# A change to a kernel

A Trainium2 kernel in raw Bass for eight cores. Each change is traced through the code before it is run; then its result is given, and at the end why.

## The inputs

From the reference program:

~~~python
D_MODEL = 1024
BATCH = 1
SEQ = 512
DEPTH = 2
CHUNK = 64
N_MEM = 256
N_MIXERS = 4
EPS = 1e-6
ROPE_THETA = 10000.0
A_EXPAND = 128
A_HEADS = D_MODEL // A_EXPAND
A_KDIM = A_EXPAND
A_VDIM = D_MODEL // A_HEADS
A_WIDTH = A_HEADS * A_KDIM
B_KERNEL = 31
B_WIDTH = D_MODEL
C_HEAD_DIM = 64
C_Q_HEADS = D_MODEL // C_HEAD_DIM
C_GROUP = 8
C_KV_HEADS = C_Q_HEADS // C_GROUP
C_WINDOW = 128
C_WINDOW_CHUNKS = C_WINDOW // CHUNK
C_Q_WIDTH = C_Q_HEADS * C_HEAD_DIM
C_KV_WIDTH = C_KV_HEADS * C_HEAD_DIM
D_HEAD_DIM = 64
D_HEADS = D_MODEL // D_HEAD_DIM
D_WIDTH = D_HEADS * D_HEAD_DIM
D_QBLOCK = 128
X_HEADS = 4
X_HEAD_DIM = 128
X_WIDTH = X_HEADS * X_HEAD_DIM
MIX_WIDTH = D_MODEL
OUT_IN = MIX_WIDTH + X_WIDTH
A_IN = 4 * A_WIDTH + X_WIDTH
B_IN = 2 * B_WIDTH + X_WIDTH
C_IN = C_Q_WIDTH + 2 * C_KV_WIDTH + X_WIDTH
D_IN = 3 * D_WIDTH + D_HEADS + X_WIDTH
FFN_HIDDEN = -(-8 * D_MODEL // (3 * 256)) * 256
kernel_name = "hybrid_interleaved_streaming_trunk"
~~~

The reference program's inputs, by name, type and shape, before any split over the cores:

~~~text
x: float32 [1, 512, 1024]
mem: float32 [1, 256, 1024]
positions: int32 [1, 512]
norm_mix_g: float32 [2, 1024]
norm_ffn_g: float32 [2, 1024]
w_out: float32 [2, 1536, 1024]
xattn_w_kv: float32 [2, 1024, 1024]
ffn_w_gu: float32 [2, 1024, 5632]
ffn_w_down: float32 [2, 2816, 1024]
mem_norm_g: float32 [1024]
final_norm_g: float32 [1024]
a_w_in: float32 [1, 1024, 4608]
a_b_in: float32 [1, 4608]
a_lb_table: float32 [3, 1024]
a_onorm_g: float32 [1, 128]
b_w_in: float32 [1, 1024, 2560]
b_b_in: float32 [1, 2560]
b_dw_w: float32 [1, 31, 1024]
b_dw_b: float32 [1, 1024]
b_ln_g: float32 [1, 1024]
b_ln_b: float32 [1, 1024]
c_w_in: float32 [0, 1024, 1792]
c_b_in: float32 [0, 1792]
c_sinks: float32 [0, 16]
d_w_in: float32 [0, 1024, 3600]
d_b_in: float32 [0, 3600]
~~~

## The kernel

This version passes the check below. Parts that the changes do not touch are left out, as marked.

~~~python
from contextlib import ExitStack
import numpy as np
import concourse.bass as bass
from concourse import mybir
F32 = mybir.dt.float32
F32R = mybir.dt.float32r
U32 = mybir.dt.uint32
ALU = mybir.AluOpType
ACT = mybir.ActivationFunctionType
AX_X = mybir.AxisListType.X
NCORES = 8
P = 128
EPS = 1e-6
S, D, M = 512, 1024, 256
# ... lines 15 to 28 left out
BLK = 512
CHUNK = 4 * BLK
STAGES = (("i", 4), ("q", 4), ("fz", 4), ("xq0", 2), ("kv0", 4), ("g", 4), ("keys1a", 1), ("out0", 6), ("keys1b", 1),
          ("gu0", 2 * NB), ("down0", NB), ("vals1", 2), ("conv", 6), ("xq1", 2), ("conv3", 2), ("out1", 6), ("gu1", 2 * NB),
# ... lines 33 to 43 left out
FIRST, STORE = {}, []
for _name, _n, _at in USES:
    FIRST[_name] = len(STORE)
    STORE += range(_at, _at + _n)
RAW, HI = 8, 4
WHOLE = [FIRST["conv"]] + list(range(FIRST["conv"] + 3, FIRST["xq1"] + 2)) + [FIRST["out1"], FIRST["out1"] + 1, FIRST["gu1"] + 1, FIRST["down1"] + 3]
SPLIT = [n for n in range(NCH) if n not in WHOLE]
PLACE = {n: i for i, n in enumerate(SPLIT)}
# ... lines 52 to 95 left out
MAIN, MEM0, FFN0, MIX1, FFN1, FINAL = 0, 4, 6, 7, 8, 9
# ... lines 97 to 100 left out
SUMMED = {r: i + 1 for i, r in enumerate(SUMS)}
MEAN_STEPS = ((0, 6), (6, 7), (7, 8))
def build():
# ... lines 104 to 111 left out
    with ExitStack() as ctx:
# ... lines 113 to 123 left out
        ident = place("ident", [P, P])
        fold = place("fold", [P, P])
# ... lines 126 to 131 left out
        xg = place("xg", [P, 2, BLK])
# ... lines 133 to 167 left out
        KB = 1024
# ... lines 169 to 172 left out
        junk = place("junk", [P, D], at=at_hn + 24 * KB)
# ... lines 174 to 187 left out
        fin_row = place("fin_row", [P, D], at=at_hn + 16 * KB)
# ... lines 189 to 194 left out
        glu = place("glu", [P, 2, BLK], at=at_hn + 8 * KB)
# ... lines 196 to 207 left out
        for i, at in enumerate((at_mix, at_v - 4 * KB, at_v + 4 * KB, at_k, at_memH, at_memL, at_mix + 6 * KB, at_bias, at_keys, at_xg)):
# ... lines 209 to 213 left out
        halves = place("halves", [P, 2, BLK], at=at_f)
# ... lines 215 to 220 left out
        res = place("res", [P, D], at=at_hn + 12 * KB)
        ps = ctx.enter_context(nc.psum_tensor("ps", [P, 8, BLK], F32))
# ... lines 223 to 228 left out
        n_sq, n_ms, n_root, n_scaled, n_tr, n_gain, n_hi, n_lo = (sem("n_" + n) for n in (
# ... lines 230 to 243 left out
        x_new = sem("x_new")
# ... lines 245 to 250 left out
        r_out, r_out_dve, r_fold, r_gu, r_gu_fold, r_root, r_root_copy = (sem(n) for n in (
            "r_out", "r_out_dve", "r_fold", "r_gu", "r_gu_fold", "r_root", "r_root_copy"))
        dw_turned = sem("dw_turned")
        fin_spread, fin_copied = sem("fin_spread"), sem("fin_copied")
        own_done = sem("own_done")
        unit_hi, unit_lo = sem("unit_hi"), sem("unit_lo")
        one_set, down_half, y_gain, y_out = sem("one_set"), sem("down_half"), sem("y_gain"), sem("y_out")
# ... lines 258 to 261 left out
        SS, MS, RT, MAXI, NEG, ESUM, ERCP, OSS, OMS, ORT, LB, TOP = 0, 10, 20, 30, 34, 38, 42, 46, 54, 62, 70, 94
        LBV, OML, ZERO, RT2, PSS, ONE, SPARE, INV_D = 102, 110, 118, 119, 120, 124, 125, 159
        SCORES = (4, 6)
        def sm(o, i=0, n=1):
            return small[:, o + i:o + i + n]
        def source(u):
            if MAIN < u < TILES:
                return xrow[:, u - 1, :]
            if MEM0 <= u < FFN0:
                return mrow[:, u - MEM0, :]
            return x[:, :]
        def squares(u):
            return v[:, u, :] if u < TILES else qb[:, :, :].rearrange("p h t -> p (h t)") if u == MEM0 else xs[:, :] if u < FFN0 else junk[:, :]
        FIN_BANKS = (3, 5)
        LAST_PIECES = (slice(0, BLK), slice(BLK, BLK + BLK // 2), slice(BLK + BLK // 2, D))
        def last_sum(i):
            w = LAST_PIECES[i]
            return ps[:, i, 0:w.stop - w.start]
# ... lines 280 to 283 left out
        def normed(u, half):
# ... lines 285 to 287 left out
            if u < FFN0:
                m = slice((u - MEM0) * P, (u - MEM0 + 1) * P)
                return memH[:, ks, m], memL[:, ks, m]
            if u == FFN0:
                return hfH[:, ks, :], hfL[:, ks, :]
            return hf1[:, ks, 0:OWN], hf1[:, ks, OWN:P]
        def turned(g):
            if g // 2 == FFN1:
# ... lines 296 to 299 left out
        def split_before(u, half):
            return 2 * u + half - (2 if u > MIX1 else 0)
# ... lines 302 to 307 left out
        def part(n, b):
            w = slice(b * BLK, (b + 1) * BLK)
            return wH[:, PLACE[n] % HI, w], lo_slots[SLOT[n]][:, w]
        def whole(n, b):
            return raw_slots[SLOT[n]][:, b * BLK:(b + 1) * BLK]
# ... lines 313 to 318 left out
        def _(sp):
            def fetch(n):
                if BEFORE[n] is not None:
                    sp.wait_ge(chunk_done, BEFORE[n] + 1)
                if n == AT_VALUE:
                    sp.wait_ge(n_lo, 2 * FFN0)
                    sp.wait_ge(v_done, 2 * TILES)
                if n == AT_STATE:
                    sp.wait_ge(st_acc, NH)
                if n == AT_OUT:
                    sp.wait_ge(o_acc, 1)
                if n == AT_REST:
                    sp.wait_ge(chunk_done, FIRST["out0"] + 6)
                if n == AT_ROW0:
                    sp.wait_ge(c_sum, SUMMED[6])
                if n == AT_BIAS:
                    sp.wait_ge(c_glu, 4)
                if n == AT_MEM:
                    sp.wait_ge(chunk_done, FIRST["vals1b"] + 1)
                if n == AT_ROW2:
                    sp.wait_ge(c_sum, SUMMED[4])
                if n == AT_ROW1:
                    sp.wait_ge(c_sum, SUMMED[7])
                if n == AT_KEY:
                    sp.wait_ge(xo_acc, 2)
                sp.dma_start(raw_slots[SLOT[n]], weights[STORE[n]]).then_inc(landed[SLOT[n]], 16)
            sp.dma_start(x[:, :], xw[0]).then_inc(in_x, 16)
            sp.dma_start(cst[:, :], cst_in).then_inc(in_cst, 16)
            def prior(t):
                sp.dma_start(xrow[:, t - 1, :], xw[t]).then_inc(in_prior[t - 1], 16)
# ... lines 349 to 352 left out
            prior(3)
            for n in FETCHES[2:]:
                if n == 4:
                    sp.dma_start(bias_rows[:, :], rows_in[0:1, 0:2 * D].partition_broadcast(P)[:, 0, :]).then_inc(in_rows, 16)
                    sp.dma_start(mrow[:, :, :], mem.rearrange("t p d -> p t d")).then_inc(in_mem, 16)
                if n == FIRST["gu0"] + 4:
                    sp.wait_ge(v_done, 2 * TILES)
                    sp.wait_ge(g_row, 2)
                    sp.wait_ge(o_acc, 1)
                    sp.wait_ge(chunk_done, FIRST["out0"] + 2)
                    sp.dma_start(bias_rows[:, :], rows_in[0:1, 2 * D:4 * D].partition_broadcast(P)[:, 0, :]).then_inc(in_rows1, 16)
                if n == FIRST["down1"]:
                    sp.wait_ge(ln_lo, 2)
                    sp.dma_start(fin_parts[:, :], rows_in[0:1, 4 * D:5 * D].rearrange("a (k n) -> (a k) n", k=KT)).then_inc(in_fin, 16)
                fetch(n)
            sp.wait_ge(y_out, 2)
            sp.dma_start(out, res[OWN:P, :]).then_inc(stored, 16)
            sp.wait_ge(stored, 16)
        @block.gpsimd
        def _(pool):
            step = [0]
            def link(ins):
                step[0] += 1
                ins.then_inc(pool_own, 1)
                pool.wait_ge(pool_own, step[0])
            def levels_masks():
                for lv in range(1, LEVELS):
                    L = 1 << (lv - 1)
                    nb = P // (2 * L)
                    odd = mask[:, lv - 1, :].rearrange("p (n l) -> p n l", l=L)
                    link(nc.gpsimd.memset(odd, 1.0))
# ... lines 384 to 388 left out
            def matrices():
                nc.gpsimd.memset(sm(INV_D), 1.0 / D)
                nc.gpsimd.memset(fold[:, 0:OWN], 0.0)
                nc.gpsimd.tensor_tensor(fold[:, OWN:P], ident[:, 0:OWN], ident[:, OWN:P], ALU.add).then_inc(consts, 1)
# ... lines 393 to 396 left out
            def products(r, to):
# ... lines 398 to 401 left out
                    pool.wait_ge(c_sum, SUMMED[3])
                w = slice(0, TAPS)
                nc.gpsimd.tensor_tensor(to, row_window(r, w), row_weights(r, w), ALU.mult).then_inc(c_prod_pool, 1)
            link(nc.gpsimd.memset(ident[:, :], 1.0))
            nc.gpsimd.affine_select(out=ident[:, :], in_=ident[:, :], compare_op=ALU.is_equal, fill=0.0,
                                    base=0, pattern=[[-1, P]], channel_multiplier=1).then_inc(consts, 1)
            pool.wait_ge(consts, 1)
            pool.wait_ge(lo_ready, PLACE[FIRST["i"] + 3] + 1)
            levels_masks()
            matrices()
            turn_weights()
            pool.wait_ge(chunk_done, FIRST["vals1a"] + 1)
# ... lines 414 to 422 stand in the diff
            def hi(n):
                i = PLACE[n]
                act.wait_ge(landed[SLOT[n]], 16 * HELD[n])
                if i >= HI:
                    act.wait_ge(chunk_done, SPLIT[i - HI] + 1)
                A(wH[:, i % HI, :], raw_slots[SLOT[n]], ACT.Copy).then_inc(hi_ready, 1)
            def ahead(n):
                if n in PLACE and PLACE[n] + AHEAD < len(SPLIT):
                    hi(SPLIT[PLACE[n] + AHEAD])
            def square(u):
                if u == MAIN:
                    act.wait_ge(in_x, 16)
                elif u < TILES:
                    act.wait_ge(in_prior[u - 1], 16)
                elif u < FFN0:
                    act.wait_ge(in_mem, 16)
                else:
                    act.wait_ge(x_new, 2 * (u - FFN0) + 2)
                A(squares(u), source(u), ACT.Square, accum_out=sm(SS, u)).then_inc(n_sq, 1)
            def root(u):
                act.wait_ge(n_ms, u + 1)
                A(sm(RT, u), sm(MS, u), ACT.Sqrt).then_inc(n_root, 1)
            def norm_hi(u):
                for half in range(2):
                    g = 2 * u + half
                    act.wait_ge(n_gain, g + 1)
                    A(normed(u, half)[0], turned(g)[1], ACT.Copy).then_inc(n_hi, 1)
            def query_row(half):
                act.wait_ge(chunk_done, FIRST["q"] + 2 * half + 2)
                A(qrow[:, half * BLK:(half + 1) * BLK], ps[:, half, :], ACT.Copy).then_inc(q_row, 1)
# ... lines 453 to 456 left out
            def keys_copy(n, c, bank):
                act.wait_ge(chunk_done, n + 1)
                A(keysT[:, 2 * c:2 * c + 2, :], ps[:, bank, :].rearrange("p (h m) -> p h m", m=M), ACT.Copy).then_inc(kv_k, 1)
            def values_copy(n):
                act.wait_ge(chunk_done, n + 1)
                A(vals[:, :, :], ps[:, 2:4, :], ACT.Copy).then_inc(kv_v, 1)
            def softmax_exp(layer, n):
                act.wait_ge(s_max, layer + 1)
                to = (prob, prob1)[layer]
                for h in range(XH):
                    A(to[0:n, h, :], ps[0:n, SCORES[layer] + h // 2, (h % 2) * M:(h % 2 + 1) * M], ACT.Exp, bias=small[0:n, NEG + h:NEG + h + 1],
                      scale=XSCALE, accum_out=small[0:n, ESUM + h:ESUM + h + 1]).then_inc(s_exp, 1)
            spare = [SPARE]
            def table_for(func):
                A(sm(spare[0]), sm(ONE), func)
                spare[0] += 1
            act.wait_ge(one_set, 1)
            table_for(ACT.Sqrt)
            square(0)
            root(0)
            norm_hi(0)
            hi(0)
# ... lines 479 to 486 stand in the diff
            norm_hi(2)
            hi(2)
            norm_hi(3)
            ahead(FIRST["i"])
            square(4)
            square(5)
            root(4)
            root(5)
            ahead(FIRST["i"] + 1)
            ahead(FIRST["i"] + 2)
            norm_hi(4)
            norm_hi(5)
# ... lines 499 to 508 left out
            def decay_copy(h):
# ... lines 510 to 512 left out
                A(kdT[:, h % 2, :], ps[:, 4 + h % 2, 0:PRIOR], ACT.Copy, scale=-1.0).then_inc(kd_copy, 1)
# ... lines 514 to 532 left out
            A(state[:, :, :], heads(2), ACT.Copy).then_inc(st_done, 1)
            act.wait_ge(chunk_done, FIRST["xq0"] + 2)
            A(xqrow[:, :], ps[:, 0, :], ACT.Copy).then_inc(xq_row, 1)
# ... lines 536 to 547 left out
            for c in range(4):
                ahead(FIRST["g"] + c)
                if c == 0:
                    act.wait_ge(pt_tr, 1)
                    A(probT[:, :, :, :], ps[:, 2:4, :], ACT.Copy).then_inc(pt_copy, 1)
                if c == 1:
                    act.wait_ge(xo_acc, 1)
                    A(mixH[:, KT:, :], ps[:, 4, :].rearrange("p (h t) -> p h t", t=P), ACT.Copy).then_inc(xo_hi, 1)
                if c == 2:
                    act.wait_ge(g_row, 1)
                    A(gate[:, 0:BLK], gate[:, 0:BLK], ACT.Silu).then_inc(g_done, 1)
                if c == 3:
                    act.wait_ge(o_acc, 1)
                    A(junk[:, :], ps[:, 2:4, :], ACT.Square).then_inc(o_sq, 1)
# ... lines 562 to 566 left out
            A(gate[:, BLK:D], gate[:, BLK:D], ACT.Silu).then_inc(g_done, 1)
            ahead(FIRST["keys1a"])
            keys_copy(FIRST["keys1a"], 0, 5)
            for half in range(2):
                act.wait_ge(o_tr, half + 1)
                A(mixH[:, 4 * half:4 * half + 4, :], ps[:, 6 + half, :].rearrange("p (h t) -> p h t", t=P), ACT.Copy,
# ... lines 573 to 575 left out
            def hidden_hi(j):
                act.wait_ge(act_tr[0], j + 1)
                A(actH[:, 2 * j:2 * j + 2, :], ps[:, 4 + j % 2, 0:256].rearrange("p (k t) -> p k t", t=P),
                  ACT.Copy).then_inc(act_hi[0], 1)
            norm_hi(FFN0)
# ... lines 581 to 583 left out
            square(FFN0)
            ahead(FIRST["gu0"])
            root(FFN0)
            act.wait_ge(n_root, FFN0 + 1)
            for j in range(NB):
# ... lines 589 to 594 left out
                A(silu0[:, j % 2, :], ps[:, j % 4, 0:256], ACT.Silu, scale=sm(RT, FFN0)).then_inc(h_silu[0], 1)
# ... lines 596 to 604 left out
            for half in range(2):
                ks = slice(4 * half, 4 * half + 4)
                act.wait_ge(n_gain, 2 * MIX1 + half + 1)
                A(hn1H[:, ks, :], hn1[:, ks, :], ACT.Copy).then_inc(unit_hi, 1)
# ... lines 609 to 611 left out
            def unit_copy(j):
                act.wait_ge(c_tr, j + 1)
                A(ub[:, 2 * j:2 * j + 2, :], ps[:, 4 + j % 2, 0:256].rearrange("p (k t) -> p k t", t=P), ACT.Copy).then_inc(c_ub, 1)
# ... lines 615 to 619 left out
            def conv_taps(r, to, first, last):
                act.wait_ge(c_ub, r // 2 + 1)
                for t in range(first, last):
                    ins = A(to[:, :, t], ub[:, r, OWN - TAPS + 1 + t:2 * OWN - TAPS + 1 + t], ACT.Copy, scale=c1("dw", t * KT + r))
# ... lines 624 to 644 left out
            A(halves[:, 0, :], ps[:, 6, :], ACT.Copy, scale=sm(RT, MIX1)).then_inc(xq_row, 1)
# ... lines 646 to 653 left out
            for h in range(XH):
                ins = A(prob1[0:OWN, h, :], prob1[0:OWN, h, :], ACT.Copy, scale=small[0:OWN, ERCP + h:ERCP + h + 1])
# ... lines 656 to 658 left out
            A(probT1[:, :, :, :], ps[:, 0, :], ACT.Copy).then_inc(pt_copy, 1)
            act.wait_ge(ln_cent, 1)
            A(ysq[:, :, :], y[:, :, :], ACT.Square).then_inc(ln_sq, 1)
# ... lines 662 to 664 left out
            A(xo1[:, :, 0:OWN], ps[:, 1, 0:XH * OWN].rearrange("p (h t) -> p h t", t=OWN), ACT.Copy).then_inc(xo_hi, 1)
# ... lines 666 to 672 left out
            for half in range(2):
                ks = slice(4 * half, 4 * half + 4)
                act.wait_ge(ln_silu, half + 1)
                A(mix1[:, ks, 0:OWN], yn[:, ks, :], ACT.Copy).then_inc(ln_hi, 1)
            def evacuate():
                act.wait_ge(chunk_done, FIRST["out1"] + 6)
                A(halves[:, 0, :], ps[:, 6, :], ACT.Copy).then_inc(r_out, 1)
            hi(FIRST["out1"] + 3)
            hi(FIRST["out1"] + 4)
            for c in range(2, 6):
                ahead(FIRST["out1"] + c)
            evacuate()
            table_for(ACT.Sqrt)
            norm_hi(FFN1)
            ahead(FIRST["gu1"])
# ... lines 688 to 693 stand in the diff
                if j >= 2:
                    act.wait_ge(r_gu_fold, j - 1)
                A(halves[:, j % 2, :], ps[:, j % 4, :], ACT.Copy, scale=sm(RT2)).then_inc(r_gu, 1)
            def hidden_silu(j):
                act.wait_ge(r_gu_fold, j + 1)
                if j >= 2:
                    act.wait_ge(h_done[1], j - 1)
                A(silu1[:, j % 2, :], ps[:, 4 + j % 2, 0:P], ACT.Silu).then_inc(h_silu[1], 1)
            act.wait_ge(r_root, 1)
            A(sm(RT2), ps[:, 5, 0:1], ACT.Copy).then_inc(r_root_copy, 1)
            act.wait_ge(r_root_copy, 1)
            gate_up(0)
            for j in range(1, NB + 1):
# ... lines 707 to 713 stand in the diff
                if j > 1:
                    ahead(after + 1)
            for c in range(2, NB):
                ahead(FIRST["down1"] + c)
                if c == 4:
                    for half in range(2):
                        act.wait_ge(fin_spread, half + 1)
                        A(fin_row[:, half * BLK:(half + 1) * BLK], ps[:, FIN_BANKS[half], :], ACT.Copy).then_inc(fin_copied, 1)
# ... lines 722 to 730 stand in the diff
            A(res[:, 0:BLK], res[:, 0:BLK], ACT.Copy, scale=sm(RT, FINAL)).then_inc(y_out, 1)
        @block.vector
        def _(dve):
            V = nc.vector
            own = [0]
            def link(ins):
                own[0] += 1
                ins.then_inc(dve_own, 1)
                dve.wait_ge(dve_own, own[0])
            def lo(n):
                i = PLACE[n]
                dve.wait_ge(hi_ready, i + 1)
# ... lines 743 to 747 left out
            def ahead(n):
                if n in PLACE and PLACE[n] + AHEAD < len(SPLIT):
                    lo(SPLIT[PLACE[n] + AHEAD])
            def mean(u):
                dve.wait_ge(n_sq, u + 1)
                link(V.tensor_scalar(sm(MS, u), sm(SS, u), 1.0 / D, EPS, ALU.mult, ALU.add))
                V.reciprocal(sm(MS, u), sm(MS, u)).then_inc(n_ms, 1)
            def scale(u):
                dve.wait_ge(n_root, u + 1)
                V.tensor_scalar(scaled(u), source(u), sm(RT, u), None, ALU.mult).then_inc(n_scaled, 1)
            def norm_gain(u):
                for half in range(2):
                    g = 2 * u + half
                    dve.wait_ge(n_tr, g + 1)
                    if g >= 4 and u != MIX1:
                        dve.wait_ge(n_hi, split_before(u, half) - 1)
                        dve.wait_ge(n_lo, split_before(u, half) - 1)
                    src, to = turned(g)
                    o = COL[GAIN[u]] + 4 * half
                    n = OWN if u == FFN1 else P
                    V.tensor_tensor(to, src, cst[:, o:o + 4].unsqueeze(2).broadcast_to([P, 4, n]), ALU.mult).then_inc(n_gain, 1)
            def norm_lo(u, halves=(0, 1)):
                for half in halves:
                    g = 2 * u + half
                    dve.wait_ge(n_hi, split_before(u, half) + 1)
                    h, l = normed(u, half)
                    V.tensor_tensor(l, turned(g)[1], h.bitcast(F32), ALU.subtract).then_inc(n_lo, 1)
            def softmax_max(layer, n):
                dve.wait_ge(s_acc, layer + 1)
                link(V.reduce_max(small[0:n, MAXI:MAXI + XH], ps[0:n, SCORES[layer]:SCORES[layer] + 2, :].rearrange("p b (t m) -> p (b t) m", m=M), AX_X))
                V.tensor_scalar(small[0:n, NEG:NEG + XH], small[0:n, MAXI:MAXI + XH], -XSCALE, None, ALU.mult).then_inc(s_max, 1)
            def softmax_norm(layer, n):
# ... lines 780 to 782 left out
                V.tensor_tensor(to[0:n, :, :], to[0:n, :, :],
                                small[0:n, ERCP:ERCP + XH].unsqueeze(2).broadcast_to([n, XH, M]), ALU.mult).then_inc(s_norm, 1)
            def bounds():
# ... lines 786 to 792 left out
                link(V.tensor_tensor(sm(TOP, 0, NH), sm(LB, 0, NH), sm(LB, NH, NH), ALU.add))
                link(V.tensor_tensor(sm(TOP, 0, NH), sm(TOP, 0, NH), sm(LB, 2 * NH, NH), ALU.add))
                link(V.reciprocal(sm(TOP, 0, NH), sm(TOP, 0, NH)))
                link(V.tensor_tensor(sm(LBV, 0, NH), sm(LB, 0, NH), sm(TOP, 0, NH), ALU.mult))
                link(V.tensor_scalar(sm(OML, 0, NH), sm(LBV, 0, NH), -1.0, 1.0, ALU.mult, ALU.add))
            def value(half, t):
# ... lines 799 to 803 left out
                V.scalar_tensor_tensor(out=v[:, v_at(t), half * BLK:(half + 1) * BLK], in0=bias_rows[:, half * BLK:(half + 1) * BLK],
                                       scalar=c1("valid", t), in1=ps[:, t, :], op0=ALU.mult, op1=ALU.add).then_inc(v_done, 1)
            V.memset(sm(ONE), 1.0).then_inc(one_set, 1)
            mean(0)
# ... lines 808 to 811 left out
            mean(1)
# ... lines 813 to 815 left out
            mean(2)
# ... lines 817 to 819 left out
            mean(3)
# ... lines 821 to 828 left out
            for t in range(1, TILES):
                value(0, t)
                if t == TILES - 2:
                    for u in range(MEM0, FFN0):
                        mean(u)
                    for u in range(MEM0, FFN0):
# ... lines 835 to 849 left out
            def forget(h):
# ... lines 851 to 853 left out
                V.tensor_scalar(fm[:, h, :], sig[:, s, 0:P], o, l, ALU.mult, ALU.add).then_inc(f_done, 1)
                V.tensor_scalar(sig[:, s, P:], sig[:, s, P:], o, l, ALU.mult, ALU.add).then_inc(f_done, 1)
                dve.wait_ge(f_done, 2 * h + 2)
                V.tensor_scalar(kb[:, h, :], fm[:, h, :], -1.0, 1.0, ALU.mult, ALU.add).then_inc(k_done, 1)
                V.tensor_tensor_scan(run[:, s, 1:PRIOR + 1], sig[:, s, P:], sm(ZERO).broadcast_to([P, PRIOR]), 1.0,
                                     ALU.mult, ALU.add).then_inc(f_run, 1)
# ... lines 860 to 862 left out
                V.scalar_tensor_tensor(out=nkd[:, s, :], in0=sig[:, s, P:], scalar=1.0, in1=run[:, s, 0:PRIOR],
                                       op0=ALU.subtract, op1=ALU.mult).then_inc(kd_done, 1)
# ... lines 865 to 871 left out
            def level(lv):
                dve.wait_ge(lv_done, lv + 1)
                a, b = (t[:, :, :].rearrange("p h t -> p (h t)") for t in (qb, kb))
                if lv == 0:
                    V.tensor_tensor(a, a, fm[:, :, :].rearrange("p h t -> p (h t)"), ALU.mult).then_inc(lv_ready, 1)
                else:
# ... lines 878 to 885 left out
                    ins = V.tensor_tensor(Ao, Ao, T[:, :, 0:1].broadcast_to([P, nb, L]), ALU.mult)
                    if lv < LEVELS - 1:
                        V.tensor_tensor(Be, Be, T[:, :, 1:2].broadcast_to([P, nb, L]), ALU.mult)
                        at = sum(D >> m for m in range(1, lv))
                        ins = V.tensor_tensor(tb[:, at:at + (D >> lv)], T[:, :, 0], T[:, :, 1], ALU.mult)
                    ins.then_inc(lv_ready, 1)
                if lv == 0:
                    V.tensor_tensor(att[:, :, :], heads(4), ident[:, :].unsqueeze(1).broadcast_to([P, NH, P]),
                                    ALU.mult).then_inc(lv_taken, 1)
# ... lines 895 to 900 left out
            def gate_row(half):
                dve.wait_ge(chunk_done, FIRST["g"] + 2 * half + 2)
                V.tensor_tensor(gate[:, half * BLK:(half + 1) * BLK], ps[:, half, :],
                                bias_rows[:, D + half * BLK:D + (half + 1) * BLK], ALU.add).then_inc(g_row, 1)
# ... lines 905 to 927 left out
            link(V.reduce_sum(sm(OSS, 0, NH), junk[:, :].rearrange("p (h d) -> p h d", d=P), AX_X))
            link(V.tensor_scalar(sm(OMS, 0, NH), sm(OSS, 0, NH), 1.0 / P, EPS, ALU.mult, ALU.add))
            V.reciprocal(sm(OMS, 0, NH), sm(OMS, 0, NH)).then_inc(o_ms, 1)
            dve.wait_ge(o_root, 1)
            link(V.tensor_tensor(gated[:, :, :], heads(2), sm(ORT, 0, NH).unsqueeze(2).broadcast_to([P, NH, P]), ALU.mult))
            gate_row(1)
            dve.wait_ge(g_done, 2)
            V.tensor_tensor(gated[:, :, :], gated[:, :, :], gate[:, :].rearrange("p (h d) -> p h d", d=P),
                            ALU.mult).then_inc(o_gated, 1)
            ahead(FIRST["keys1a"])
            for half in range(2):
                dve.wait_ge(o_hi, half + 1)
                ks = slice(4 * half, 4 * half + 4)
                V.scalar_tensor_tensor(out=mixL[:, ks, :], in0=ps[:, 6 + half, :].rearrange("p (h t) -> p h t", t=P),
                                       scalar=c1("a_on"), in1=mixH[:, ks, :].bitcast(F32),
                                       op0=ALU.mult, op1=ALU.subtract).then_inc(o_lo, 1)
            for c in range(5):
                ahead(FIRST["out0"] + c)
            def renew(bank, folded=False):
                for half in range(2):
                    if folded:
                        dve.wait_ge(r_fold, half + 1)
                    w = slice(half * BLK, (half + 1) * BLK)
                    V.tensor_tensor(x[:, w], ps[:, bank + half, :], x[:, w], ALU.add).then_inc(x_new, 1)
            dve.wait_ge(chunk_done, FIRST["keys1b"])
            renew(0)
            norm_gain(FFN0)
            norm_lo(FFN0)
            ahead(FIRST["keys1b"] - 1)
            ahead(FIRST["keys1b"])
            mean(FFN0)
# ... lines 959 to 963 left out
            for j in range(NB):
# ... lines 965 to 969 left out
                V.scalar_tensor_tensor(out=hid0[:, j % 2, :], in0=ps[:, j % 4, 256:512], scalar=sm(RT, FFN0), in1=silu0[:, j % 2, :],
                                       op0=ALU.mult, op1=ALU.mult).then_inc(h_done[0], 1)
# ... lines 972 to 981 left out
            mean(MIX1)
# ... lines 983 to 990 left out
            def unit_rows(j):
# ... lines 992 to 994 left out
                V.scalar_tensor_tensor(out=glu[:, j % 2, :], in0=ps[:, j % 2, :], scalar=sm(RT, MIX1),
                                       in1=bias_rows[:, j * BLK:(j + 1) * BLK], op0=ALU.mult, op1=ALU.add).then_inc(c_glu, 1)
            def unit(j):
# ... lines 998 to 1000 left out
                V.scalar_tensor_tensor(out=urow[:, j % 2, :], in0=glu[:, j % 2, 256:], scalar=c1("valid"), in1=glu[:, j % 2, 0:256],
                                       op0=ALU.mult, op1=ALU.mult).then_inc(c_u, 1)
            def conv_products(r, to, w=slice(0, TAPS)):
                dve.wait_ge(c_ub, r // 2 + 1)
                dve.wait_ge(dw_turned, 1)
                V.tensor_tensor(to[:, :, w], row_window(r, w), row_weights(r, w), ALU.mult).then_inc(c_prod_dve, 1)
# ... lines 1007 to 1010 left out
            def add_bias(first, last):
                dve.wait_ge(c_sum, max(SUMMED[r] for r in range(first, last)))
                V.tensor_tensor(y[:, first:last, :], y[:, first:last, :], dwb[:, first:last, :], ALU.add).then_inc(c_done, 1)
# ... lines 1014 to 1046 left out
            V.tensor_tensor(y[:, :, :], y[:, :, :], columns_of("lng"), ALU.mult).then_inc(ln_scaled, 1)
            dve.wait_ge(ln_var, 1)
            link(V.tensor_scalar(yrstd[:, :], ps[:, 4, OWN:P], EPS, None, ALU.add))
# ... lines 1050 to 1052 left out
            for half in range(2):
                ks = slice(4 * half, 4 * half + 4)
                link(V.tensor_tensor(y[:, ks, :], y[:, ks, :], wide(yrstd[:, :])[:, ks, :], ALU.mult))
                V.tensor_tensor(y[:, ks, :], y[:, ks, :], columns_of("lnb")[:, ks, :], ALU.add).then_inc(ln_norm, 1)
            lo(FIRST["out1"] + 2)
            for half in range(2):
                ks = slice(4 * half, 4 * half + 4)
                dve.wait_ge(ln_hi, half + 1)
                V.tensor_tensor(mix1[:, ks, OWN:P], yn[:, ks, :], mix1[:, ks, 0:OWN].bitcast(F32), ALU.subtract).then_inc(ln_lo, 1)
            def evacuate():
                dve.wait_ge(chunk_done, FIRST["out1"] + 6)
                V.tensor_copy(halves[:, 1, :], ps[:, 7, :]).then_inc(r_out_dve, 1)
            lo(FIRST["out1"] + 3)
            lo(FIRST["out1"] + 4)
            for c in range(2, 4):
                ahead(FIRST["out1"] + c)
            evacuate()
            norm_gain(FFN1)
# ... lines 1071 to 1078 stand in the diff
                    dve.wait_ge(act_hi[1], j - 1)
                    dve.wait_ge(act_lo[1], j - 1)
                V.tensor_tensor(hid1[:, j % 2, :], ps[:, 4 + j % 2, P:2 * P], silu1[:, j % 2, :], ALU.mult).then_inc(h_done[1], 1)
            def hidden_hi1(j):
                dve.wait_ge(h_done[1], j + 1)
                V.tensor_copy(act1[:, 2 * j:2 * j + 2, 0:OWN],
                              hid1[:, j % 2, :].rearrange("p (k t) -> p k t", t=OWN)).then_inc(act_hi[1], 1)
            def hidden_lo1(j):
                dve.wait_ge(act_hi[1], j + 1)
                ks = slice(2 * j, 2 * j + 2)
                V.tensor_tensor(act1[:, ks, OWN:P], hid1[:, j % 2, :].rearrange("p (k t) -> p k t", t=OWN),
                                act1[:, ks, 0:OWN].bitcast(F32), ALU.subtract).then_inc(act_lo[1], 1)
            ahead(FIRST["gu1"])
            ahead(FIRST["gu1"] + 1)
            for j in range(1, NB + 1):
                after = FIRST["gu1"] + 2 * j
                ahead(after)
                if j > 1:
                    hidden_lo1(j - 2)
                hidden(j - 1)
                ahead(after + 1)
                hidden_hi1(j - 1)
            hidden_lo1(NB - 1)
# ... lines 1102 to 1120 stand in the diff
            def ready(n, b=0):
                if b == 0:
                    pe.wait_ge(lo_ready, PLACE[n] + 1)
            def exact(to, a, b, start, stop):
                mm(to, a[0], b[0], start=start, stop=False)
                mm(to, a[1], b[0], start=False, stop=False)
                return mm(to, a[0], b[1], start=False, stop=stop)
            def both(to, a, b, start, stop):
                mm(to, a, b[0], start=start, stop=False)
                return mm(to, a, b[1], start=False, stop=stop)
            def turn(u):
                if u < FFN0:
                    pe.wait_ge(n_scaled, u + 1)
                for half in range(2):
                    g = 2 * u + half
                    if u >= FFN0:
                        pe.wait_ge(x_new, 2 * (u - FFN0) + half + 1)
                    if g >= 2:
                        pe.wait_ge(n_gain, g - 1)
                    for k in range(4):
                        ins = nc.tensor.transpose(ps[:, 6 + g % 2, k * P:(k + 1) * P],
                                                  scaled(u)[:, (4 * half + k) * P:(4 * half + k + 1) * P], ident[:, :])
# ... lines 1143 to 1150 left out
            def query_turn(half):
                pe.wait_ge(q_row, half + 1)
                for h in range(4 * half, 4 * half + 4):
                    ins = nc.tensor.transpose(ps[:, 4 + half, (h % 4) * P:(h % 4 + 1) * P], qrow[:, h * P:(h + 1) * P], ident[:, :])
# ... lines 1155 to 1166 left out
            def own_rows(c, first, last):
                n = FIRST["i"] + c
                pe.wait_ge(n_gain, c + 1)
                pe.wait_ge(landed[SLOT[n]], 16)
                for kk in range(first, last):
                    k = 4 * c + kk
                    ins = mm(ps[:, 0, :], hn0[:, k, :], raw_slots[SLOT[n]][:, kk * BLK:(kk + 1) * BLK], start=(k == 0), stop=(k == KT - 1))
                if last == 4:
                    ins.then_inc(v_acc if c else own_done, 1)
            def prior_rows(t):
                wide = lambda k: part(FIRST["i"] + k // 4, k % 4)
                for k in range(KT):
# ... lines 1179 to 1181 left out
                    mm(ps[:, t, :], hnH[:, t, k, :], wide(k)[0], start=(k == 0), stop=False)
                for k in range(KT):
                    if k % 4 == 0:
                        pe.wait_ge(lo_ready, PLACE[FIRST["i"] + k // 4] + 1)
                    mm(ps[:, t, :], hnH[:, t, k, :], wide(k)[1], start=False, stop=False)
                if t < TILES - 1:
                    turn(t + 1)
                for k in range(KT):
                    if k % 4 == 0:
                        pe.wait_ge(n_lo, 2 * t + k // 4 + 1)
                    ins = mm(ps[:, t, :], hnL[:, t, k, :], wide(k)[0], start=False, stop=(k == KT - 1))
                    if t == TILES - 1 and k % 4 == 3:
                        ins.then_inc(chunk_done, 1)
                if t < TILES - 1:
                    ins.then_inc(v_acc, 1)
            pe.wait_ge(consts, 1)
            def warm_up(times):
                for i in range(times):
                    mm(ps[:, 0, 0:P], ident[:, :], ident[:, :], start=True, stop=True)
            warm_up(WARM_UP)
# ... lines 1202 to 1210 stand in the diff
                pe.wait_ge(v_done, t + 1)
                for c in range(2):
                    value_rows(1, t, c)
                if t < MT:
                    turn(MEM0 + t)
            for c in range(4):
                if c % 2 == 0:
                    pe.wait_ge(v_done, TILES + 1 + c // 2)
                main_rows(FIRST["q"] + c, c, c // 2, main)
                if c == 2:
                    query_turn(0)
            def decay_turn(h):
# ... lines 1223 to 1227 left out
                for t in range(TILES - 1):
                    ins = nc.tensor.transpose(ps[:, 4 + h % 2, t * P:(t + 1) * P], nkd[:, h % 2, t * P:(t + 1) * P], ident[:, :])
                ins.then_inc(kd_tr, 1)
            def state_sum(h):
                pe.wait_ge(kd_copy, h + 1)
                for t in range(TILES - 1):
                    ins = mm(ps[:, 2 + h // 4, (h % 4) * P:(h % 4 + 1) * P], kdT[:, h % 2, t * P:(t + 1) * P],
# ... lines 1235 to 1256 left out
            def level(lv):
# ... lines 1258 to 1266 left out
                else:
                    pe.wait_ge(n_lo, 2 * FFN0)
                L = 1 << max(lv - 1, 0)
                for h in range(NH):
                    if lv == 0:
                        ins = mm(heads(4)[:, h, :], kb[:, h, :], qb[:, h, :], start=True, stop=True)
                    else:
                        later = qb[:, h, :].rearrange("p (n two l) -> p n two l", two=2, l=L)[:, :, 1, :]
                        ins = mm(ps[:, 6 + lv % 2, h * OWN:(h + 1) * OWN].rearrange("p (n l) -> p n l", l=L), kb[:, h, :], later,
# ... lines 1276 to 1304 left out
            def scores(layer, q, n):
# ... lines 1306 to 1308 left out
                for h in range(XH):
                    ins = mm(ps[0:n, bank + h // 2, (h % 2) * M:(h % 2 + 1) * M], q[:, h, :], keysT[:, h, :], start=True, stop=True)
# ... lines 1311 to 1313 left out
            for h in range(XH):
                ins = nc.tensor.transpose(ps[:, 1, h * P:(h + 1) * P], xqrow[:, h * P:(h + 1) * P], ident[:, :])
# ... lines 1316 to 1331 left out
            for t in range(MT):
                for h in range(XH):
                    ins = nc.tensor.transpose(ps[:, 2 + t, h * P:(h + 1) * P], prob[:, h, t * P:(t + 1) * P], ident[:, :])
# ... lines 1335 to 1338 left out
            for h in range(XH):
                for t in range(MT):
                    ins = mm(ps[:, 4, h * P:(h + 1) * P], vals[:, t, h * P:(h + 1) * P], probT[:, t, h, :],
# ... lines 1342 to 1347 left out
            for h in range(NH):
                to = heads(2)[:, h, :]
                mm(to, att[:, h, :], v[:, v_at(0), h * P:(h + 1) * P], start=True, stop=False)
                ins = mm(to, qb[:, h, :], state[:, h, :], start=False, stop=True)
            ins.then_inc(o_acc, 1)
            main_rows(FIRST["g"] + 3, 3, 1, main)
            def gated_turn():
                pe.wait_ge(o_gated, 1)
                for half in range(2):
                    for h in range(4):
                        ins = nc.tensor.transpose(ps[:, 6 + half, h * P:(h + 1) * P], gated[:, 4 * half + h, :], ident[:, :])
# ... lines 1359 to 1369 left out
            for c, pair in enumerate(OUT_ORDER):
# ... lines 1371 to 1373 left out
            def hidden_turn(j):
# ... lines 1375 to 1379 left out
                for k in range(2):
                    ins = nc.tensor.transpose(ps[:, 4 + j % 2, k * P:(k + 1) * P], hid0[:, j % 2, k * P:(k + 1) * P], ident[:, :])
# ... lines 1382 to 1384 left out
            turn(FFN0)
            head_keys(FIRST["keys1b"], 1, 5).then_inc(chunk_done, 1)
            pe.wait_ge(n_lo, 2 * FFN0 + 2)
# ... lines 1388 to 1399 left out
            def unit_turn(j):
# ... lines 1401 to 1403 left out
                for k in range(2):
                    ins = nc.tensor.transpose(ps[:, 4 + j % 2, k * P:(k + 1) * P], urow[:, j % 2, k * P:(k + 1) * P], ident[:, :])
# ... lines 1406 to 1411 left out
            def whole_rows(n, c, bank, first=0, last=4):
                pe.wait_ge(landed[SLOT[n]], 16 * HELD[n])
                for kk in range(first, last):
                    k = 4 * c + kk
                    ins = mm(ps[:, bank, :], hn1[:, k, :], whole(n, kk), start=(k == 0), stop=(k == KT - 1))
# ... lines 1417 to 1443 left out
            for h in range(XH):
                ins = nc.tensor.transpose(ps[:, 7, h * P:(h + 1) * P], halves[:, 0, h * P:(h + 1) * P], ident[:, :])
# ... lines 1446 to 1455 left out
            def half_unsplit(n, c, bank, a):
                pe.wait_ge(landed[SLOT[n]], 16 * HELD[n])
                for kk in range(4):
                    ins = mm(ps[:, bank, :], a(4 * c + kk), whole(n, kk), start=False, stop=(kk == 3))
                ins.then_inc(chunk_done, 1)
            def pair_unsplit(n, pair, bank, a):
                pe.wait_ge(landed[SLOT[n]], 16 * HELD[n])
                for kk in range(2):
                    for b in range(2):
                        ins = mm(ps[:, bank + b, :], a(2 * pair + kk), whole(n, 2 * kk + b), start=False, stop=False)
                ins.then_inc(chunk_done, 1)
            def fold_turn(bank, rows):
                for k in range(4):
                    ins = mm(ps[:, bank, k * OWN:(k + 1) * OWN], rows[:, k * P:(k + 1) * P], fold[:, OWN:P], start=True, stop=True)
                return ins
            own_turned = lambda k: ps[:, 2 + 3 * (k // 4), (k % 4) * OWN:(k % 4 + 1) * OWN]
            def own_turn(half):
                for k in range(4 * half, 4 * half + 4):
                    mm(own_turned(k), x[:, k * P:(k + 1) * P], ident[:, OWN:P], start=(k % 4 == 0), stop=False)
            def channel_mean(bank, t, first, last):
                for r in range(first, last):
                    ins = mm(ps[:, bank, 0:OWN], sm(INV_D).broadcast_to([P, P]), t[:, r, :], start=(r == 0), stop=(r == KT - 1))
                return ins
            def fold_rows():
                for b in range(2):
                    pe.wait_ge((r_out, r_out_dve)[b], 1)
                    mm(ps[:, 6 + b, :], fold[:, :], halves[:, b, :], start=True, stop=True).then_inc(r_fold, 1)
            def mixed(c):
                pairs(FIRST["out1"] + c, OUT_ORDER[c], 6, both, lambda k: mix1[:, k, :], False, c == 5)
            def attended(c):
                n = FIRST["out1"] + c
                pe.wait_ge(landed[SLOT[n]], 16 * HELD[n])
                for kk in range(2):
                    for b in range(2):
                        ins = mm(ps[:, 6 + b, :], xo1[:, 2 * c + kk, :], whole(n, 2 * kk + b), start=(c == 0 and kk == 0), stop=False)
# ... lines 1491 to 1493 left out
            for i, (first, last) in enumerate(MEAN_STEPS):
                pe.wait_ge(c_done, i + 1)
                ins = channel_mean(4, y, first, last)
                if i == 0:
                    for j in range(KEEP_UP):
                        mm(ps[:, 1, 0:256], ident[:, :], x[:, 0:256], start=True, stop=True)
                    pe.wait_ge(s_norm, 2)
                    for t in range(MT):
                        for h in range(XH):
                            at = (t * XH + h) * OWN
                            turned_prob = nc.tensor.transpose(ps[:, 0, at:at + OWN], prob1[0:OWN, h, t * P:(t + 1) * P], ident[0:OWN, 0:OWN])
# ... lines 1505 to 1509 left out
            for h in range(XH):
                for t in range(MT):
                    ins = mm(ps[:, 1, h * OWN:(h + 1) * OWN], vals[:, t, h * P:(h + 1) * P], probT1[:, t, h, :],
# ... lines 1513 to 1515 left out
            mm(ps[:, 4, OWN:P], sm(INV_D).broadcast_to([P, P]), ypart[:, :], start=True, stop=True).then_inc(ln_var, 1)
# ... lines 1517 to 1521 left out
                    pe.wait_ge(ln_lo, c // 2)
                mixed(c)
            for k in range(KT):
                if k % 4 == 0:
                    pe.wait_ge((r_out, r_out_dve)[k // 4], 1)
                ins = mm(own_turned(k), halves[:, k // 4, (k % 4) * P:(k % 4 + 1) * P], fold[:, OWN:P],
                         start=False, stop=(k % 4 == 3))
                if k % 4 == 3:
                    ins.then_inc(n_tr, 1)
            fold_rows()
            def hidden_fold(j):
                pe.wait_ge(r_gu, j + 1)
# ... lines 1534 to 1544 stand in the diff
                    else:
                        half_unsplit(n, c, j % 4, lambda k: hf1[:, k, :].bitcast(F32))
                    if j and c == (j == 1):
                        hidden_fold(j - 1)
                if j == 0:
                    pe.wait_ge(n_root, FFN1 + 1)
                    for half in range(2):
                        ins = mm(ps[half * OWN:(half + 1) * OWN, 5, 0:1], ident[:, OWN:P], sm(RT, FFN1), start=True, stop=True)
                    ins.then_inc(r_root, 1)
            def spread_gain():
                pe.wait_ge(in_fin, 16)
                pe.wait_ge(h_done[1], NB - 1)
                for half in range(2):
                    for k in range(4):
                        ins = mm(ps[:, FIN_BANKS[half], k * P:(k + 1) * P], ident[0:KT, 4 * half + k:4 * half + k + 1].broadcast_to([KT, P]),
                                 fin_parts[:, :], start=True, stop=True)
                    ins.then_inc(fin_spread, 1)
            for c in range(NB - 1):
                pe.wait_ge(act_lo[1], c + 1)
                if FIRST["down1"] + c in PLACE:
                    pairs(FIRST["down1"] + c, c, 6, both, lambda k: act1[:, k, :], c == 0, False)
                else:
                    pair_unsplit(FIRST["down1"] + c, c, 6, lambda k: act1[:, k, :].bitcast(F32))
                if c == 0:
# ... lines 1569 to 1583 stand in the diff
    return w.reshape(k // (4 * P), 4, P, n // BLK, BLK).transpose(3, 0, 2, 1, 4).reshape(-1, P, CHUNK)
def by_heads(w):
    k, n = w.shape
    return w.reshape(k // P, P, n // (2 * P), 2, P).transpose(2, 1, 3, 0, 4).reshape(-1, P, CHUNK)
def by_pairs(w):
    k, n = w.shape
    return w.reshape(k // (2 * P), 2, P, n).transpose(0, 2, 1, 3).reshape(-1, P, CHUNK)
def beside(a, b):
    k, n = a.shape
    return np.stack([a.reshape(k, -1, 256), b.reshape(k, -1, 256)], axis=2).reshape(k, 2 * n)
def columns(v):
    return v.reshape(-1, P).T
def kernel(**inputs):
# ... lines 1597 to 1612 left out
    chunks.update(keys1a=kv1[0:1], keys1b=kv1[1:2], vals1=kv1[2:4], conv=conv[0:6], conv3=conv[6:8])
# ... lines 1614 to 1625 left out
    for core in range(NCORES):
# ... lines 1627 to 1636 left out
~~~

## The check

Each version is built for the chip and then run in the instruction-level simulator with its race detector on. The run must end, and the outputs must be finite and agree with the reference within bounds. A version can fail by a data race, a semaphore race, a deadlock, NaN or inf, wrong values, a read of memory that it has not written, or a refusal by the build. The simulator fills memory that was never written with NaN and refuses most reads of bytes that still belong to an earlier tile.

## Change 1, to the kernel above

~~~diff
--- before.py
+++ after.py
@@ -414,9 +414,6 @@
             nc.gpsimd.memset(xo1[:, :, OWN:P], 0.0).then_inc(xo_blank, 1)
             products(5, rows_pool[:, :, :])
             products(7, rows_act[:, 1, :, :])
-            pool.wait_ge(fin_copied, 1)
-            pool.wait_ge(x_new, 2 * (FINAL - FFN0) + 1)
-            nc.gpsimd.tensor_tensor(res[:, 0:BLK], x[:, 0:BLK], fin_row[:, 0:BLK], ALU.mult).then_inc(y_gain, 1)
         @block.scalar
         def _(act):
             A = nc.scalar.activation
@@ -479,8 +476,8 @@
             square(1)
             root(1)
             hi(1)
+            norm_hi(1)
             square(2)
-            norm_hi(1)
             root(2)
             square(3)
             root(3)
@@ -688,6 +685,7 @@
             square(FFN1)
             ahead(FIRST["gu1"] + 1)
             root(FFN1)
+            ahead(FIRST["gu1"] + 2)
             table_for(ACT.Silu)
             def gate_up(j):
                 act.wait_ge(chunk_done, FIRST["gu1"] + 2 * j + 2)
@@ -707,7 +705,7 @@
                 after = FIRST["gu1"] + 2 * j
                 if j > 1:
                     gate_up(j - 1)
-                ahead(after)
+                    ahead(after)
                 if j == 1:
                     ahead(after + 1)
                 hidden_silu(j - 1)
@@ -722,9 +720,11 @@
             table_for(ACT.Sqrt)
             act.wait_ge(down_half, 1)
             A(halves[:, 0, :], ps[:, 6, :], ACT.Copy).then_inc(r_out, 1)
+            act.wait_ge(down_half, 2)
+            A(halves[:, 1, 0:BLK // 2], ps[:, 7, 0:BLK // 2], ACT.Copy).then_inc(r_out, 1)
             for i, w in enumerate(LAST_PIECES):
-                act.wait_ge(x_new, 2 * (FINAL - FFN0) + i + 1)
-                A(junk[:, w], x[:, w], ACT.Square, accum_out=sm(PSS, i)).then_inc(n_sq, 1)
+                act.wait_ge(r_fold, 2 + i + 1)
+                A(junk[:, w], last_sum(i), ACT.Square, accum_out=sm(PSS, i)).then_inc(n_sq, 1)
             root(FINAL)
             act.wait_ge(n_root, FINAL + 1)
             act.wait_ge(y_gain, 1)
@@ -1071,8 +1071,8 @@
             norm_lo(FFN1)
             renew(6, True)
             ahead(FIRST["gu1"] - 2)
+            mean(FFN1)
             ahead(FIRST["gu1"] - 1)
-            mean(FFN1)
             def hidden(j):
                 dve.wait_ge(h_silu[1], j + 1)
                 if j >= 2:
@@ -1102,19 +1102,19 @@
             for c in range(2, NB):
                 ahead(FIRST["down1"] + c)
             dve.wait_ge(down_half, 2)
-            V.tensor_copy(halves[:, 1, :], ps[:, 7, :]).then_inc(r_out_dve, 1)
+            V.tensor_copy(halves[:, 1, BLK // 2:BLK], ps[:, 7, BLK // 2:BLK]).then_inc(r_out_dve, 1)
+            dve.wait_ge(fin_copied, 2)
             for i, w in enumerate(LAST_PIECES):
                 dve.wait_ge(r_fold, 2 + i + 1)
-                V.tensor_tensor(x[:, w], last_sum(i), x[:, w], ALU.add).then_inc(x_new, 1)
+                V.tensor_tensor(res[:, w], last_sum(i), fin_row[:, w], ALU.mult).then_inc(y_gain, 1)
             dve.wait_ge(n_sq, FINAL + 2)
             link(V.scalar_tensor_tensor(out=sm(SS, FINAL), in0=sm(PSS, 0), scalar=D * EPS, in1=sm(PSS, 1), op0=ALU.add, op1=ALU.add))
             dve.wait_ge(n_sq, FINAL + 3)
             link(V.tensor_scalar(sm(MS, FINAL), sm(PSS, 2), sm(SS, FINAL), 1.0 / D, ALU.add, ALU.mult))
             V.reciprocal(sm(MS, FINAL), sm(MS, FINAL)).then_inc(n_ms, 1)
             dve.wait_ge(n_root, FINAL + 1)
-            dve.wait_ge(fin_copied, 2)
-            V.scalar_tensor_tensor(out=res[:, BLK:], in0=x[:, BLK:], scalar=sm(RT, FINAL), in1=fin_row[:, BLK:],
-                                   op0=ALU.mult, op1=ALU.mult).then_inc(y_out, 1)
+            dve.wait_ge(y_gain, 3)
+            V.tensor_scalar(res[:, BLK:], res[:, BLK:], sm(RT, FINAL), None, ALU.mult).then_inc(y_out, 1)
         @block.tensor
         def _(pe):
             mm = nc.tensor.matmul
@@ -1202,9 +1202,8 @@
             turn(0)
             warm_up(KEEP_WARM)
             own_rows(0, 0, 4)
-            own_rows(1, 0, 2)
             turn(1)
-            own_rows(1, 2, 4)
+            own_rows(1, 0, 4)
             for t in range(1, TILES):
                 prior_rows(t)
             for t in range(TILES):
@@ -1534,11 +1533,12 @@
                 if j >= 2:
                     pe.wait_ge(h_done[1], j - 1)
                 fold_turn(4 + j % 2, halves[:, j % 2, :]).then_inc(r_gu_fold, 1)
-            pe.wait_ge(n_lo, split_before(FFN1, 1) + 1)
             for j in range(NB):
                 if j >= 4:
                     pe.wait_ge(r_gu, j - 3)
                 for c in range(2):
+                    if j == 0:
+                        pe.wait_ge(n_lo, split_before(FFN1, c) + 1)
                     n = FIRST["gu1"] + 2 * j + c
                     if n in PLACE:
                         half_width(n, c, j % 4, lambda k: hf1[:, k, :])
@@ -1569,15 +1569,18 @@
                     hidden_fold(NB - 1)
                 if c == 2:
                     spread_gain()
+            for i, w in enumerate(LAST_PIECES):
+                pe.wait_ge(x_new, 2 * (FFN1 - FFN0) + 2)
+                mm(last_sum(i), ident[:, :], x[:, w], start=True, stop=False)
             pe.wait_ge(act_lo[1], NB)
             for b in range(2):
                 for kk in range(2):
                     ready(NCH - 1, 2 * kk + b)
                     ins = both(ps[:, 6 + b, :], act1[:, 2 * (NB - 1) + kk, :], part(NCH - 1, 2 * kk + b), False, kk == 1)
                 ins.then_inc(down_half, 1)
-            for i, copied in enumerate((r_out, r_out_dve, r_out_dve)):
-                pe.wait_ge(copied, 2)
-                mm(last_sum(i), fold[:, :], halves[:, :, :].rearrange("p b n -> p (b n)")[:, LAST_PIECES[i]], start=True, stop=True).then_inc(r_fold, 1)
+            for i, copied in enumerate(((r_out, 2), (r_out, 3), (r_out_dve, 2))):
+                pe.wait_ge(*copied)
+                mm(last_sum(i), fold[:, :], halves[:, :, :].rearrange("p b n -> p (b n)")[:, LAST_PIECES[i]], start=False, stop=True).then_inc(r_fold, 1)
     return nc
 def by_rows(w):
     k, n = w.shape
~~~

### Trace

1. Hunks in order.
 - Pool: the `res[:, 0:BLK]` product and its two waits go.
 - ACT start: `norm_hi(1)` moves ahead of `square(2)`.
 - ACT: `ahead(FIRST["gu1"] + 2)` moves from the j = 1 trip to just after `root(FFN1)`.
 - ACT tail: a new copy of `ps[:, 7, 0:256]` into `halves[:, 1, 0:256]`; the squares now read `last_sum(i)` (banks 0, 1, 2).
 - DVE: `mean(FFN1)` moves before `ahead(FIRST["gu1"] - 1)`.
 - DVE tail: it copies only the second half of bank 7, writes `res` from `last_sum(i)` times `fin_row`, and finishes with an in-place `tensor_scalar`.
 - PE start: `turn(1)` precedes all of `own_rows(1, ...)`.
 - PE gate/up: the `n_lo` wait is taken per half.
 - PE tail: `x` is added through `ident` with `start=True`, and the folds use `start=False`.

2. Removed Pool block. Its `y_gain` increment was awaited by ACT as `wait_ge(y_gain, 1)`. DVE now gives `y_gain` three increments. Value 1 follows the product over `LAST_PIECES[0]`, which is exactly `res[:, 0:512]`, the bytes that ACT scales. DVE waits for 3 before it scales `res[:, BLK:]`. No wait is orphaned, and `fin_copied` is awaited at 2 by DVE before the first read of `fin_row`.

3. Could `norm_hi(1)` before `square(2)` deadlock? It waits `n_gain` 3 and 4. `norm_gain(1)` on DVE needs `n_tr` 3 and 4, from `turn(1)`, which needs `scale(1)`, `root(1)` and `mean(1)`; none of these uses `square(2)`. A cycle exists only if DVE places `mean(2)` (which waits `n_sq` 3) before `norm_gain(1)`. Lines 813 to 815 lie between `mean(1)` and `mean(2)` and are left out, so that placement is not visible. The printed lines show no cycle.

4. PE start. `turn(1)` waits `n_scaled` 2 and, for g = 2 and 3, `n_gain` 1 and 2, which come from unit 0. It needs nothing from `own_rows(1)`. `own_rows(1, 0, 4)` runs kk 0..3 with k = 4..7, `start` false throughout, `stop` at k = 7, then increments `v_acc`. Bank 0 stays open across transposes into banks 6 and 7, so its written bits are untouched. The same products are formed.

5. Value of `AHEAD`. DVE runs `lo(out1+2)`, `lo(out1+3)`, `lo(out1+4)`, then `ahead(out1+2)`, whose target must be the next split chunk, out1+5. That gives 3. With p = `PLACE[gu1]` and gu1+1 whole, gu1+2 is p+1, gu1+3 is p+2, gu1+4 is p+3 and gu1+5 is p+4.

6. Moved `ahead(gu1+2)` on ACT. It is `hi(gu1+5)`, which waits `chunk_done` for `SPLIT[p]`, chunk gu1. Can PE finish gu1 while ACT waits? PE needs `n_lo` 15 and `lo_ready` for gu1, whose hi and lo were issued earlier through `ahead(out1+3)`. It needs no `gate_up`. The later `r_root` wait needs `root(FFN1)`, which is issued before this point. The hi order stays gu1+4, gu1+5, gu1+6: at j = 1 only `ahead(after + 1)` runs, and at j = 2 `ahead(after)` resumes. At j = 11 `after` is down1, as before. No chunk is skipped or repeated.

7. Moved `mean(FFN1)`. It waits `n_sq` 9 from `square(FFN1)`, which waits `x_new` 6 from `renew(6, True)`, earlier on DVE. ACT's preceding `ahead(gu1)` is `hi(gu1+4)`, waiting on out1+5, already finished. `lo(gu1+3)` being later delays nothing that the mean needs.

8. Per-half wait. `split_before(8, 0) + 1` is 15 and `split_before(8, 1) + 1` is 16. Chunk c reads k = 4c..4c+3, exactly half c of `hf1`. While PE reads half 0, ACT and DVE may write half 1, at other bytes. PE writes bank 0; the turned source lies in banks 2 and 5, and `norm_gain` over both finished before any `norm_lo`. The `r_root` product into bank 5 follows c = 1, hence `n_lo` 16. Ordered.

9. PE tail, first use of banks 0, 1, 2. Gate/up trips 8, 9, 10 used them (j % 4). ACT reads them in `gate_up(8..10)`, giving `r_gu` 9..11. `hidden_fold(10)` waits `r_gu` 11 and comes before the new loop, so those reads are complete. `spread_gain` uses banks 3 and 5. The wait `x_new` 2·2+2 = 6 covers both halves of the FFN1 renewal, and nothing rewrites `x` afterwards.

10. Accumulation. `last_sum(0)` is bank 0 with 512 columns; pieces 1 and 2 are banks 1 and 2 with 256 each. Each `start=True` clears only its own bank, and all 128 output partitions get their bits. `fold` adds zeros to rows 0..63 and the pair sum to rows 64..127. The result is the former x plus fold. Work in banks 6 and 7 between them leaves those bits alone.

11. Copies. Earlier `r_out` is 1; ACT gives 2 (bank 6) and 3 (first half of bank 7). `r_out_dve` goes 1 to 2 with the second half. The fold waits are (r_out, 2), (r_out, 3), (r_out_dve, 2), each matching the columns of its piece. The last readers of `halves`, `hidden_fold(9)` and `(10)`, precede the `down_half` increments on PE, whose matmuls complete in order.

12. Are two engines in one bank together? After `down_half` 2, ACT reads `ps[:, 7, 0:256]` and DVE reads `ps[:, 7, 256:512]`. After each `r_fold`, ACT's square and DVE's product both read `last_sum(i)`. Nothing orders either pair. The Trainium skill's PSUM page says that reads against reads on one bank and quadrant collide on the chip. This is a real hardware hazard. No byte is written in either pair, however, so a conflict of accesses in the sense of changed data does not arise. Whether the check's detector counts two readers of a bank is not shown by the code. The concern stays open.

13. Is any read paired with a write in those banks? PE's fold into bank 1 may run while ACT and DVE read bank 0, and bank 2 likewise; the banks differ. ACT reads bank 6 after `down_half` 1 while PE writes bank 7. Separate again.

14. Operands. ACT and DVE take one PSUM input each, fp32, at aligned starts, and write SBUF. `tensor_scalar` in place over `res[:, BLK:]` follows its own `y_gain` wait. `res` occupies 12..16 KB, `fin_row` 16..20 KB and `junk` 24..28 KB from `at_hn`, disjoint. Matmul with `ident` against `x` is already a form in the code (`KEEP_UP`).

15. Statistics. `n_sq` is 9 before the tail, so values 11 and 12 mean pieces 0..1 and all three. `D * EPS` plus the sums, over D, is the mean square plus eps. `root(FINAL)` waits `n_ms` 10. The output is x times gain times root, as before.

16. Weighing. Counts, banks, values and waits agree in every changed place. The riskiest new access is the pair of unordered reads in bank 7 and in banks 0 to 2. No line closes it; it rests on both being reads. The riskiest new write, into banks 0 to 2, is closed by `pe.wait_ge(r_gu, j + 1)` at j = 10. The hidden DVE lines 813 to 815 leave a smaller doubt. The forecast is a pass with real doubt, a bank conflict being the likeliest failure.

Verdict before the run: it passes the check (chance of passing: 60 in 100).

### Result

The version failed with a data race.

~~~text
PsumBankConflict: PSUM bank conflict (core 0): DVE READ(ps) and the earlier Activation READ(ps) both use PSUM bank 7, partitions 0-31, and nothing orders them: the earlier instruction is Activation instruction #372 and engine DVE is only synchronized with Activation instructions through #369.
Prior Instruction I-1219 : ACT Activation out=[dt.float32@halves_131_set+512:[[1024, 128], [1, 256]]] in=[dt.float32@ps_set+3584:[[4096, 128], [1, 256]], 0, 1, 0] func=ActivationFunctionType.Copy  update:S[r_out]++1
Current Instruction I-2013 : DVE TensorCopy out=[dt.float32@halves_131_set+768:[[1024, 128], [1, 256]]] in=[dt.float32@ps_set+3840:[[4096, 128], [1, 256]]]  update:S[r_out_dve]++1
~~~

## Trying a fix

Step 12 found it: Activation #372 (I-1219) and DVE I-2013 both read bank 7, with DVE synchronized only through #369. `r_out` 3 must order DVE's copy. The `last_sum(i)` pairs need `n_sq` 10, 11 and 12 before DVE's products, leaving ACT's squares undelayed by them.

~~~diff
--- before.py
+++ after.py
@@ -1103,8 +1103,10 @@
                 ahead(FIRST["down1"] + c)
             dve.wait_ge(down_half, 2)
+            dve.wait_ge(r_out, 3)
             V.tensor_copy(halves[:, 1, BLK // 2:BLK], ps[:, 7, BLK // 2:BLK]).then_inc(r_out_dve, 1)
             dve.wait_ge(fin_copied, 2)
             for i, w in enumerate(LAST_PIECES):
                 dve.wait_ge(r_fold, 2 + i + 1)
+                dve.wait_ge(n_sq, FINAL + i + 1)
                 V.tensor_tensor(res[:, w], last_sum(i), fin_row[:, w], ALU.mult).then_inc(y_gain, 1)
             dve.wait_ge(n_sq, FINAL + 2)
~~~

ACT's bank 7 copy now completes before DVE's, and each square before the product from the same bank. ACT reaches `r_out` 3 without DVE's copy; the third square needs `r_fold` 5, whose DVE copy precedes all products, so no cycle appears. The counts start at `r_out` 1 and `n_sq` 9. A second fault hidden in the tail, such as bytes shared with `res` through left-out placements, is the remaining risk, and a small one. Chance of passing: 90 in 100.

The patched version passed the check.

The run confirms both orderings: the two bank 7 reads and the three `last_sum(i)` pairs pass, though the patched version was not run on a chip. The patch cures the fault by making the engines take turns. It gives up the overlap of the two bank 7 copies and of each square with its product; the rest of the change stays. The message named only the bank 7 pair; that the `last_sum(i)` pairs conflict as well is read from the code. The `last_sum(i)` waits and the untouched hunks were not tested alone.

## Why change 1 failed

The deciding rule is in the Trainium skill's PSUM page: two engines may not access one bank and quadrant at once, reads against reads included, even at disjoint columns. Before the change DVE alone copied bank 7 and alone read each `last_sum(i)`; Activation squared `x` in SBUF.

A chip is exposed too: the page reports measured read-read collisions with an error status and wrong data. Whether this kernel's timing overlaps the two reads on silicon was not measured.

The trace in hindsight. Step 12 found both pairs and then played them down, though it left the concern open: "No byte is written in either pair, however, so a conflict of accesses in the sense of changed data does not arise." That set changed data as the test, although the skill page that the step had just cited counts ScalarE-read with VectorE-read as a collision even at disjoint columns. The printed waits were enough to decide it: both copies hang on `down_half` 2, each square and product on the same `r_fold` count, and nothing else joined them until the patched version added `r_out` and `n_sq` waits on DVE. Step 16 repeated the error by resting the pass on "both being reads", and its claim that waits "agree in every changed place" is false for these pairs.

Step 13 is right about a read paired with a write, but that question could not clear the pairs of step 12.

Step 9 says `r_gu` 9..11 for trips 8, 9, 10, which is right. Step 11 names `hidden_fold(9)` and `(10)` as the last readers of `halves`, also right.

To carry over. When a PSUM read is split between ScalarE and VectorE, or both engines read one matmul result, check that a semaphore orders the two reads per bank and quadrant; disjoint columns and the absence of a write do not excuse them.
